# Two-layer trunk: gated FFNs around an attention, GLA and SGU mixer

A Trainium2 kernel in Tile, and a series of changes to it. Each change is traced through the code, then its result is given.

The kernel runs two layers over 256 tokens, held as two 128-row tiles in `xt`; each layer is a gated FFN, a mixing phase (softmax attention, gated linear attention and a spatial gating unit) and a second gated FFN. Activations and weights are split into a high and a low F32R part, and `mm3` sums three products of these parts into PSUM. SBUF tiles and the eight PSUM banks are allocated once and reused through rings, views and alternating banks. Each helper records an `Op` in `Plan`, whose `hist` turns overlapping reads and writes of a tensor into dependencies, with PSUM tracked per bank and 32-partition quadrant. `issue` then emits the ops in an order drawn from modelled costs, taking an op only after all its dependencies have been emitted.

## The inputs

The reference program's inputs, by name, type and shape:

~~~text
x: float32 [1, 256, 1024]
ffn1_norm: float32 [2, 1024]
ffn1_w_gate: float32 [2, 1024, 2816]
ffn1_w_up: float32 [2, 1024, 2816]
ffn1_w_down: float32 [2, 2816, 1024]
mix_norm: float32 [2, 1024]
w_in: float32 [2, 1024, 2320]
attn_q_norm: float32 [2, 64]
attn_k_norm: float32 [2, 64]
attn_sinks: float32 [2, 8]
sgu_v_norm: float32 [2, 256]
sgu_w: float32 [2, 4, 128, 128]
sgu_b: float32 [2, 4, 128]
gla_w_gate_up: float32 [2, 16, 256]
gla_b_gate: float32 [2, 256]
gla_out_norm: float32 [2, 64]
w_out: float32 [2, 1024, 1024]
ffn2_norm: float32 [2, 1024]
ffn2_w_gate: float32 [2, 1024, 2816]
ffn2_w_up: float32 [2, 1024, 2816]
ffn2_w_down: float32 [2, 2816, 1024]
~~~

## The kernel

This version passes the check below.

~~~python
from contextlib import ExitStack
import concourse.bass as bass
import concourse.tile as tile
from concourse import mybir
from concourse.masks import make_identity
from concourse._compat import with_exitstack
F32 = mybir.dt.float32
F32R = mybir.dt.float32r
BF16 = mybir.dt.bfloat16
U32 = mybir.dt.uint32
AF = mybir.ActivationFunctionType
ALU = mybir.AluOpType
AX = mybir.AxisListType
ENG = mybir.EngineType
P = 128
D = 1024
KC = D // P
DFF = 2816
FB = 256
NJ = DFF // FB
L = 2
EPS = 1e-6
NEG = -1e30
W_IN = (512, 272, 512, 512, 512)
UW = 1024
RAW_BUFS = 4
HL_BUFS = 10
class Op:
    __slots__ = ("eng", "cost", "call", "deps", "succ", "rank", "bulk", "index", "end", "left", "ready")
    def __init__(self, eng, cost, call, bulk, index):
        self.eng, self.cost, self.call, self.bulk, self.index = eng, cost, call, bulk, index
        self.deps, self.succ, self.rank, self.end, self.ready = set(), [], 0.0, 0.0, 0.0
class Plan:
    LAT = 0.15
    SLACK = 0.5
    DMA_LAT = 2.0
    def __init__(self, nc):
        self.nc = nc
        self.ops = []
        self.hist = {}
        self.psum = set()
        self.last_bulk = None
    def _region(self, ap):
        t = ap.tensor.name
        dims = [tuple(x) for x in ap.ap]
        row, parts = dims[0]
        first, off = divmod(ap.offset, row)
        size = 2 if ap.dtype == BF16 else 4
        pm = 0
        for q in range(first // 32, (first + parts - 1) // 32 + 1):
            pm |= 1 << q
        if t in self.psum:
            return t, pm, 1
        spans = [(off, 1)]
        for step, n in sorted(dims[1:], key=lambda d: d[0]):
            if step == 0 or n == 1:
                continue
            out = []
            for a, w in spans:
                if step <= w:
                    out.append((a, w + step * (n - 1)))
                else:
                    out.extend((a + i * step, w) for i in range(n))
            spans = out
        fm = 0
        for a, w in spans:
            a, b = a * size // 32, ((a + w) * size - 1) // 32
            fm |= ((1 << (b - a + 1)) - 1) << a
        return t, pm, fm
    def add(self, eng, cost, call, writes, reads, bulk=False, after=()):
        op = Op(eng, cost, call, bulk, len(self.ops))
        for ap, w in [(a, True) for a in writes] + [(a, False) for a in reads]:
            t, pm, fm = self._region(ap)
            bank = t in self.psum
            kept = []
            for entry in self.hist.get(t, ()):
                o, p2, f2, w2 = entry
                hit = pm & p2 and fm & f2
                if o is not op and ((hit and (w or w2)) or (bank and o.eng != eng)):
                    op.deps.add(o)
                if not (w and o is not op and hit and p2 & ~pm == 0 and f2 & ~fm == 0):
                    kept.append(entry)
            kept.append((op, pm, fm, w))
            self.hist[t] = kept
        op.deps.update(after)
        if bulk:
            if self.last_bulk is not None:
                op.deps.add(self.last_bulk)
            self.last_bulk = op
        self.ops.append(op)
        return op
    def _space(self, *aps):
        return any(a.tensor.name in self.psum for a in aps)
    def mm(self, out, lhsT, rhs, start=True, stop=True, bulk=False):
        n = rhs.free_size()
        cost = n / 2400.0 + 0.012 if lhsT.dtype == F32R else 4 * n / 2400.0 + 0.005
        return self.add("PE", cost, lambda: self.nc.tensor.matmul(out, lhsT, rhs, start=start, stop=stop),
                        [out], [lhsT, rhs], bulk)
    def turn(self, out, in_, ident):
        return self.add("PE", 0.056 if in_.dtype == F32R else 0.109, lambda: self.nc.tensor.transpose(out=out, in_=in_, identity=ident),
                        [out], [in_, ident])
    def act(self, out, in_, func=AF.Copy, scale=1.0, bias=0.0, accum=None, extra=0.0, after=()):
        cost = ((61 if self._space(in_) else 112) + out.free_size()) / 1200.0 + extra
        reads, writes, kw = [in_], [out], {}
        for name, v in (("scale", scale), ("bias", bias)):
            if not isinstance(v, float):
                reads.append(v)
                cost += 0.093
        if accum is not None:
            writes.append(accum)
            kw["accum_out"] = accum
            cost += 0.093
        if func != AF.Copy:
            kw["bias"] = bias
        if func == AF.Copy and isinstance(scale, float) and scale == 1.0:
            call = lambda: self.nc.scalar.copy(out=out, in_=in_)
        else:
            call = lambda: self.nc.scalar.activation(out=out, in_=in_, func=func, scale=scale, **kw)
        return self.add("ACT", cost, call, writes, reads, after=after)
    def vec(self, name, after=(), **kw):
        aps = {k: v for k, v in kw.items() if hasattr(v, "tensor")}
        writes = [v for k, v in aps.items() if k in ("out", "accum_out")]
        reads = [v for k, v in aps.items() if k not in ("out", "accum_out")]
        n = max(v.free_size() for v in aps.values())
        psum = self._space(*aps.values())
        if name in ("tensor_scalar", "tensor_copy") and not psum:
            n //= 2
        cost = ((62 if psum else 66) + n) / 960.0
        cost += 0.063 * any(k.startswith("scalar") for k in aps)
        return self.add("DVE", cost, lambda: getattr(self.nc.vector, name)(**kw), writes, reads, after=after)
    def power(self, out, in0, in1):
        return self.add("POOL", 0.3 + 0.165 * out.free_size(),
                        lambda: self.nc.gpsimd.tensor_tensor(out=out, in0=in0, in1=in1, op=ALU.pow), [out], [in0, in1])
    def pool(self, cost, call, writes, reads=()):
        return self.add("POOL", cost, call, writes, reads)
    def load(self, out, in_):
        nbytes = out.free_size() * out.partition_size() * 4
        return self.add("DMA", max(0.1, nbytes / 360e3), lambda: self.nc.sync.dma_start(out=out, in_=in_), [out], [])
    def load_small(self, out, in_):
        return self.add("ACT", 0.1, lambda: self.nc.scalar.dma_start(out=out, in_=in_), [out], [])
    def store(self, out, in_, queue):
        eng, dma = (("DMA", self.nc.sync), ("ACT", self.nc.scalar))[queue]
        return self.add(eng, 0.1, lambda: dma.dma_start(out=out, in_=in_), [], [in_])
    def _lat(self, a, b):
        if a.eng == "DMA":
            return self.DMA_LAT + (self.SLACK if b.eng == "PE" else 0.0)
        if a.eng == b.eng:
            return 0.0 if a.eng == "PE" else 0.05
        return self.LAT + (self.SLACK if b.eng == "PE" else 0.0)
    def issue(self):
        for op in self.ops:
            op.left = len(op.deps)
            for d in op.deps:
                d.succ.append(op)
        for op in reversed(self.ops):
            op.rank = op.cost + max((self._lat(op, s) + s.rank for s in op.succ), default=0.0)
        engines = ("PE", "ACT", "DVE", "POOL", "DMA")
        free = dict.fromkeys(engines, 0.0)
        waiting = {e: [] for e in engines}
        for op in self.ops:
            if op.left == 0:
                waiting[op.eng].append(op)
        todo = len(self.ops)
        while todo:
            best = None
            for e in engines:
                if not waiting[e]:
                    continue
                t = max(free[e], min(o.ready for o in waiting[e]))
                if best is None or t < best[0]:
                    best = (t, e)
            t, e = best
            op = max((o for o in waiting[e] if o.ready <= t), key=lambda o: (not o.bulk, o.rank, -o.index))
            waiting[e].remove(op)
            op.call()
            free[e] = op.end = t + op.cost
            todo -= 1
            for s in op.succ:
                s.ready = max(s.ready, op.end + self._lat(op, s))
                s.left -= 1
                if s.left == 0:
                    waiting[s.eng].append(s)
        self.total = max(free.values())
@with_exitstack
def hybrid_trunk(ctx: ExitStack, tc: tile.TileContext, x_in, norms, w_gu1, w_d1, w_in, w_out,
                 w_gu2, w_d2, pcol, prow, sgu_wT, gla_wg, out):
    nc = tc.nc
    pl = Plan(nc)
    sb = ctx.enter_context(tc.tile_pool(name="sb", bufs=1))
    ps = ctx.enter_context(tc.tile_pool(name="ps", bufs=1, space=bass.MemoryType.PSUM))
    def tile_(name, *shape, dtype=F32, rows=P):
        return sb.tile([rows] + list(shape), dtype, tag=name, name=name)
    class Ring:
        def __init__(self, name, n, *shape, dtype=F32):
            self.tiles = [tile_(f"{name}{i}", *shape, dtype=dtype) for i in range(n)]
            self.i = -1
        def __call__(self):
            self.i += 1
            return self.tiles[self.i % len(self.tiles)]
    banks = {}
    for name in ("acc0", "acc1", "acc2", "acc3", "gu0", "gu1", "tr0", "tr1"):
        banks[name] = ps.tile([P, 512], F32, tag=name, name=name)
        pl.psum.add(banks[name].tensor.name)
    turns = {"gu": 0, "tr": 0}
    wide_turn = [0]
    def bank(kind):
        if kind == "wide":
            wide_turn[0] += 1
            return banks[("gu0", "tr0", "gu1", "tr1")[wide_turn[0] % 4]]
        if kind in turns:
            turns[kind] ^= 1
            return banks[f"{kind}{turns[kind]}"]
        return banks[kind]
    def cut(ap, pattern, **kw):
        return ap.rearrange(pattern, **kw)
    def spread(ap, shape):
        return ap.unsqueeze(len(ap.shape)).broadcast_to(shape)
    ident, ident_r = tile_("ident", P), tile_("ident_r", P, dtype=F32R)
    mhalf = tile_("mhalf", 8)
    amask = tile_("amask", 2, P)
    tri, upp, bdm = tile_("tri", P), tile_("upp", P), tile_("bdm", P)
    gcol = tile_("gcol", 3 * L, KC)
    xt = [tile_(f"x{t}", D) for t in range(2)]
    hx = tile_("hx", KC, 2, 2 * P, dtype=F32R)
    hT = [[hx[:, :, i, t * P:(t + 1) * P] for i in range(2)] for t in range(2)]
    ones, R = tile_("ones", P), tile_("R", 2 * P)
    mix_a = [tile_(f"ma{i}", 2, 4, P, dtype=F32R) for i in range(2)]
    mix_b = [cut(hT[1][i], "p (t c) q -> p t c q", t=2) for i in range(2)]
    q_hl = tile_("q_hl", 8, 2, 64, dtype=F32R)
    a_third = [cut(cut(q_hl[:, 4 * i:4 * i + 4], "p h a d -> p (h a d)"), "p (t f q) -> p t f q", t=2, f=2)
               for i in range(2)]
    uv = tile_("uv", 2, 512)
    vn = uv[:, :, 256:512]
    E = [cut(cut(uv, "p t c -> p (t c)"), "p (h k q) -> p h k q", h=8, k=1), tile_("e1", 8, 2, P)]
    flat = cut(E[1], "p h k q -> p (h k q)")
    acts = [flat[:, i * FB:(i + 1) * FB] for i in range(4)]
    gates_ = [flat[:, (4 + i) * FB:(5 + i) * FB] for i in range(2)]
    zs = [flat[:, i * 512:(i + 1) * 512] for i in range(4)]
    hg = Ring("hg", 2, 4, P)
    junk = cut(E[0], "p h k q -> p (h k q)").bitcast(BF16)[:, 0:D]
    raws = Ring("raw", RAW_BUFS, UW)
    his, los = Ring("wh", HL_BUFS, UW, dtype=F32R), Ring("wl", HL_BUFS, UW, dtype=F32R)
    rings = {}
    def small(name, n, depth=4):
        if name not in rings:
            rings[name] = Ring(name, depth, n)
        return rings[name]()
    col, row = tile_("col", 6), tile_("row", 328)
    sinks, og, vg = row[:, 0:8], row[:, 8:72], row[:, 72:328]
    wg = tile_("wg", 256, rows=17)
    wsT = tile_("wsT", 4, P)
    kT = [tile_(f"kT{i}", 2, 2, P, dtype=F32R) for i in range(2)]
    kgain = tile_("kgain", 1)
    lrT = tile_("lrT", 2, P, rows=17)
    v_pad = tile_("v_pad", 2, 2, 4, 64)
    kst = tile_("kst", 3, 256)
    attnT = tile_("attnT", 2, 2, 2, P)
    qn_ring = Ring("qn", 1, 8, 64)
    va = [tile_(f"va{t}", P) for t in range(2)]
    lr = [tile_(f"lr{t}", 16) for t in range(2)]
    kn = [tile_(f"kn{t}", 2, 2, 64) for t in range(2)]
    glog = tile_("glog", 2, 256)
    ep, em = tile_("ep", 2, 2, P), tile_("em", 2, 2, P)
    dec = tile_("dec", 2, 2, 2)
    qk = [tile_(f"qk{t}", 512) for t in range(2)]
    cg = tile_("cg", 2, 256)
    S = tile_("S", 3, 2, P)
    t2 = Ring("t2", 3, 512)
    class Unit:
        def __init__(self, src, width):
            self.src, self.width, self.h = src, width, None
        def split(self):
            w = self.width
            raw, self.h, self.l = raws(), his(), los()
            pl.load(raw[:, :w], self.src)
            pl.act(self.h[:, :w], raw[:, :w])
            for a, b in ((0, w // 2), (w // 2, w)):
                pl.vec("tensor_tensor", out=self.l[:, a:b], in0=raw[:, a:b], in1=self.h[:, a:b].bitcast(F32),
                       op=ALU.subtract)
    def units_of(src, width, n):
        return [Unit(src[:, i * width:(i + 1) * width], width) for i in range(n)]
    def ready(units):
        for u in units:
            if u.h is None:
                u.split()
    g = nc.gpsimd
    def select(t, pattern, base, mult, cmp, fill):
        pl.pool(0.3, lambda: g.affine_select(out=t, in_=t, pattern=pattern, base=base, channel_multiplier=mult,
                                             compare_op=cmp, fill=fill), [t], [t])
    def fill(t, v):
        pl.pool(0.1 + t.free_size() / 1100.0, lambda: g.memset(t, v), [t])
    pl.pool(0.5, lambda: make_identity(nc, ident), [ident])
    pl.vec("tensor_copy", out=ident_r, in_=ident)
    fill(mhalf, -0.5)
    fill(ones, 1.0)
    pl.load_small(gcol, norms)
    for t in range(2):
        for n in range(2):
            s = slice(n * 512, (n + 1) * 512)
            pl.load(xt[t][:, s], x_in[t * P:(t + 1) * P, s])
    def constants():
        fill(lrT, 1.0)
        for t in (v_pad, kst, attnT, amask, bdm):
            fill(t, 0.0)
        select(amask[:, 0, :], [[1, P]], 0, -1, ALU.is_gt, NEG)
        select(amask[:, 1, :], [[-1, P]], 0, 1, ALU.is_ge, NEG)
        fill(tri, 1.0 / 16.0)
        fill(tri[0:64, 64:128], 0.0)
        select(tri, [[1, P]], 0, -1, ALU.is_ge, 0.0)
        fill(upp, 1.0 / 16.0)
        fill(upp[64:128, 0:64], 0.0)
        select(upp, [[-1, P]], 0, 1, ALU.is_gt, 0.0)
        fill(bdm[0:64, 0:64], 1.0)
        fill(bdm[64:128, 64:128], 1.0)
    rstd = [None, None]
    last_silu = [None]
    def rsqrt_mean(name, n, ssum, scale):
        v = small("v" + name, n)
        pl.vec("tensor_scalar", out=v, in0=ssum, scalar1=scale, scalar2=EPS, op0=ALU.mult, op1=ALU.add)
        r = small("r" + name, n)
        pl.power(r, v, mhalf[:, :n])
        return r
    def split_psum(hi, lo, src):
        pl.act(hi, src)
        pl.vec("tensor_tensor", out=lo, in0=src, in1=hi.bitcast(F32), op=ALU.subtract)
    def mm3(dst, ah, al, wh, wl, start, stop):
        for i, (lhs, rhs) in enumerate(((ah, wh), (ah, wl), (al, wh))):
            pl.mm(dst, lhs, rhs, start=start and i == 0, stop=stop and i == 2, bulk=True)
    def residual(t, acc, scale, step):
        for c in range(0, D, step):
            s = slice(c, c + step)
            pl.vec("scalar_tensor_tensor", out=xt[t][:, s], in0=acc[c // 512][:, c % 512:c % 512 + step],
                   scalar=scale, in1=xt[t][:, s], op0=ALU.mult, op1=ALU.add)
    def norm(t, i):
        hi, lo = hT[t]
        for n in range(2):
            s = slice(4 * n, 4 * n + 4)
            tr = cut(bank("tr"), "p (k q) -> p k q", k=4)
            for k in range(4):
                pl.turn(tr[:, k, :], xt[t][:, (4 * n + k) * P:(4 * n + k + 1) * P], ident)
            h = hg()
            pl.vec("tensor_tensor", out=h, in0=tr, in1=spread(gcol[:, i, s], [P, 4, P]), op=ALU.mult)
            pl.act(hi[:, s, :], h)
            pl.vec("tensor_tensor", out=lo[:, s, :], in0=h, in1=hi[:, s, :].bitcast(F32), op=ALU.subtract)
        ss = small("ss1", 1)
        pl.act(junk, xt[t], AF.Square, accum=ss)
        rstd[t] = rsqrt_mean("n", 1, ss, 1.0 / D)
    def ffn_phase(l, gu, dn):
        acc = [[banks["acc0"], banks["acc1"]], [banks["acc2"], banks["acc3"]]]
        g_units = [units_of(gu[l, j], UW, 4) for j in range(NJ)]
        z_turn = [2]
        d_units = [units_of(dn[l, j], UW, 2) for j in range(NJ)]
        act_tiles = {}
        aT = [[cut(mix_a[i][:, s], "p (t f) q -> p t f q", t=2) for i in range(2)] for s in range(2)] + [a_third]
        def gate_up(j, t):
            o = bank("gu")
            hi, lo = hT[t]
            for kc in range(KC):
                u = g_units[j][kc // 2]
                s = slice((kc % 2) * 512, (kc % 2) * 512 + 512)
                mm3(o, hi[:, kc, :], lo[:, kc, :], u.h[:, s], u.l[:, s], kc == 0, kc == KC - 1)
            sg, a = gates_[t], acts[2 * (j % 2) + t]
            pl.act(sg, o[:, 0:FB], AF.Silu, scale=rstd[t], extra=1.283 if j == 0 and t == 0 else 0.0)
            last_silu[0] = pl.ops[-1]
            pl.vec("scalar_tensor_tensor", out=a, in0=o[:, FB:2 * FB], scalar=rstd[t], in1=sg,
                   op0=ALU.mult, op1=ALU.mult)
            act_tiles[j, t] = a
        def row_scale():
            b = bank("tr")
            d = hg()
            for t in range(2):
                pl.vec("tensor_scalar", out=d[:, t, :], in0=ident, scalar1=rstd[t], scalar2=None, op0=ALU.mult)
                pl.mm(b[:, t * P:(t + 1) * P], ones, d[:, t, :])
            pl.act(R, b[:, 0:2 * P])
        def gate_up_turned(j, b):
            z = zs[z_turn[0] % 4]
            z_turn[0] += 1
            for i in range(2):
                u, o = g_units[j][2 * b + i], bank("wide")
                for kc in range(KC):
                    c = slice(kc * P, (kc + 1) * P)
                    pl.mm(o, u.h[:, c], hx[:, kc], start=kc == 0, stop=False, bulk=True)
                    pl.mm(o[:, 256:512], u.l[:, c], hx[:, kc, 0, :], start=False, stop=kc == KC - 1, bulk=True)
                pl.act(z[:, i * 256:(i + 1) * 256], o[:, 256:512])
                pl.vec("tensor_tensor", out=z[:, i * 256:(i + 1) * 256], in0=o[:, 0:256],
                       in1=z[:, i * 256:(i + 1) * 256], op=ALU.add)
            z2 = cut(z, "p (i q) -> p i q", i=2)
            pl.vec("tensor_tensor", out=z2, in0=z2, in1=R.unsqueeze(1).broadcast_to([P, 2, 256]), op=ALU.mult)
            pl.act(z[:, 0:256], z[:, 0:256], AF.Silu)
            last_silu[0] = pl.ops[-1]
            a = z[:, 256:512]
            pl.vec("tensor_tensor", out=a, in0=a, in1=z[:, 0:256], op=ALU.mult)
            hi, lo = (x[:, :, b, :] for x in aT[j % 3])
            split_psum(hi, lo, cut(a, "p (t q) -> p t q", t=2))
        def turn_act(j):
            tr = cut(bank("tr"), "p (t f q) -> p t f q", t=2, f=2)
            for t in range(2):
                for f in range(2):
                    pl.turn(tr[:, t, f, :], act_tiles[j, t][:, f * P:(f + 1) * P], ident)
            split_psum(aT[j % 3][0], aT[j % 3][1], tr)
        def down(j, t):
            hi, lo = aT[j % 3]
            for f, n in ((0, 0), (1, 0), (0, 1), (1, 1)):
                u = d_units[j][f]
                s = slice(n * 512, (n + 1) * 512)
                mm3(acc[t][n], hi[:, t, f, :], lo[:, t, f, :], u.h[:, s], u.l[:, s],
                    j == 0 and f == 0, j == NJ - 1 and f == 1)
        ready(g_units[0])
        gate_up(0, 0)
        gate_up(0, 1)
        row_scale()
        turn_act(0)
        for j in range(1, NJ):
            ready(g_units[j])
            gate_up_turned(j, 0)
            gate_up_turned(j, 1)
            ready(d_units[j - 1])
            down(j - 1, 0)
            if j < NJ - 2:
                down(j - 1, 1)
            elif j == NJ - 1:
                down(j - 2, 1)
        ready(d_units[NJ - 1])
        def finish_a():
            down(NJ - 1, 0)
            return acc[0]
        def finish_b():
            down(NJ - 2, 1)
            down(NJ - 1, 1)
            return acc[1]
        return finish_a, finish_b, 0.5
    def mix_phase(l):
        pl.load(col, pcol[l])
        pl.load(row, prow[l].partition_broadcast(P))
        pl.vec("tensor_tensor", out=kgain, in0=col[:, 0:1], in1=col[:, 1:2], op=ALU.mult)
        pl.load(wg, gla_wg[l])
        pl.load(wsT, sgu_wT[l])
        select(wsT, [[0, 4], [1, P]], 0, -1, ALU.is_ge, 0.0)
        off, i_units = 0, []
        for n in W_IN:
            us = []
            for s in (2, 2, 2, 2) if n == 512 else (3, 3, 2):
                us.append((Unit(w_in[l, :, off:off + s * n], s * n), s))
                off += s * n
            i_units.append(us)
        o_units = units_of(w_out[l], D, KC)
        def proj(i, t, name):
            n = W_IN[i]
            ready([u for u, _ in i_units[i]])
            o = banks[name]
            hi, lo = hT[t]
            kc = 0
            for u, s in i_units[i]:
                for q in range(s):
                    c = slice(q * n, (q + 1) * n)
                    mm3(o[:, :n], hi[:, kc, :], lo[:, kc, :], u.h[:, c], u.l[:, c], kc == 0, kc == KC - 1)
                    kc += 1
            return o
        def group_rs(src, n, scale=1.0):
            sq = cut(t2()[:, :n * 64], "p (g c) -> p g c", c=64)
            pl.act(sq, src, AF.Square, scale=scale)
            ssum = small(f"ss{n}", n)
            pl.vec("tensor_reduce", out=ssum, in_=sq, axis=AX.X, op=ALU.add)
            return rsqrt_mean(f"g{n}", n, ssum, 1.0 / 64)
        def queries(t, o):
            o = cut(o, "p (h d) -> p h d", d=64)
            r = group_rs(o, 8, rstd[t])
            rr = small("rr8", 8)
            pl.vec("tensor_scalar", out=rr, in0=r, scalar1=rstd[t], scalar2=None, op0=ALU.mult)
            qn = qn_ring()
            pl.vec("tensor_tensor", out=qn, in0=o, in1=spread(rr, [P, 8, 64]), op=ALU.mult)
            pl.act(q_hl[:, :, 0, :], qn)
            pl.vec("tensor_tensor", out=q_hl[:, :, 1, :], in0=qn, in1=q_hl[:, :, 0, :].bitcast(F32), op=ALU.subtract)
            for i in range(2):
                b = bank("tr")
                tr = cut(b.bitcast(F32R), "p (c q) -> p c q", c=4)
                for c in range(4):
                    pl.turn(tr[:, c, :], cut(q_hl[:, 4 * i + c], "p a d -> p (a d)"), ident_r)
                dst, src = mix_a[i][:, t], cut(b, "p (c q) -> p c q", c=4)
                if i == 0:
                    pl.act(dst, src)
                else:
                    pl.vec("tensor_copy", out=dst, in_=src)
        def keys_values(t, o):
            pl.vec("tensor_scalar", out=lr[t], in0=o[:, 256:272], scalar1=rstd[t], scalar2=None, op0=ALU.mult)
            ko = cut(o[:, 0:128], "p (h d) -> p h d", d=64)
            r = group_rs(ko, 2, rstd[t])
            rr = small("rr2", 2)
            pl.vec("tensor_scalar", out=rr, in0=r, scalar1=rstd[t], scalar2=None, op0=ALU.mult)
            pl.vec("tensor_tensor", out=kn[t], in0=ko.unsqueeze(2).broadcast_to([P, 2, 2, 64]),
                   in1=rr.unsqueeze(2).unsqueeze(3).broadcast_to([P, 2, 2, 64]), op=ALU.mult)
            pl.act(va[t], o[:, 128:256], scale=rstd[t])
            tr = cut(bank("tr"), "p (c q) -> p c q", c=4)
            pl.turn(tr[0:16, 2, :], lr[t], ident)
            for g in range(2):
                pl.turn(tr[:, g, :], cut(kn[t][:, g], "p a d -> p (a d)"), ident)
            pl.vec("tensor_copy", out=lrT[0:16, t, :], in_=tr[0:16, 2, :])
            pl.act(kT[0][:, :, t, :], tr[:, 0:2, :], scale=kgain)
            pl.vec("scalar_tensor_tensor", out=kT[1][:, :, t, :], in0=tr[:, 0:2, :], scalar=kgain,
                   in1=kT[0][:, :, t, :].bitcast(F32), op0=ALU.mult, op1=ALU.subtract)
        def decay():
            z = cut(bank("gu"), "p (t c) -> p t c", t=2)
            for t in range(2):
                pl.mm(z[:, t, :], lrT[:, t, :], wg)
            a = cut(t2(), "p (t c) -> p t c", t=2)
            load = pl.add("ACT", 1.283, lambda: nc.scalar.preload_act_table_set("natural_log_exp_and_others"),
                          [], [], after=[last_silu[0]])
            pl.act(a, z, AF.Abs, after=[load])
            pl.act(a, a, AF.Exp, scale=-1.0)
            pl.act(a, a, AF.Ln, bias=1.0)
            pl.vec("scalar_tensor_tensor", out=glog, in0=z, scalar=0.0, in1=a, op0=ALU.min, op1=ALU.subtract)
            bT = cut(bank("gu"), "p (t r c) -> p t r c", t=2, r=2)
            for t in range(2):
                for p in range(2):
                    pl.mm(bT[:, t, p, :], glog[:, t, p * P:(p + 1) * P], tri)
            pl.act(ep, bT, AF.Exp)
            pl.act(em, bT, AF.Exp, scale=-1.0)
            bl = cut(bank("gu"), "p (t c) -> p t c", t=2)
            for t in range(2):
                pl.mm(bl[:, t, :], upp, glog[:, t, :])
            pl.act(kst[0:64, 0:3:2, :], bl[0:64], AF.Exp)
            pl.act(kst[64:128, 1, :], bl[64:128, 0], AF.Exp)
            pl.vec("tensor_copy", out=dec, in_=ep[:, :, :, 63::64])
        def gla_qk(t, o):
            pl.act(qk[t], o, scale=rstd[t])
            tr = cut(bank("tr"), "p (c q) -> p c q", c=4)
            for c in range(4):
                pl.turn(tr[:, c, :], qk[t][:, c * P:(c + 1) * P], ident)
            pl.vec("scalar_tensor_tensor", out=ep[:, t], in0=tr[:, 0:2, :], scalar=0.125, in1=ep[:, t],
                   op0=ALU.mult, op1=ALU.mult)
            pl.vec("tensor_tensor", out=em[:, t], in0=tr[:, 2:4, :], in1=em[:, t], op=ALU.mult)
            for c in range(2 - t):
                s = slice(64 * c, 64 * c + 64)
                n = 2 * t + c
                pl.vec("tensor_tensor", out=kst[s, n, :], in0=qk[t][s, 256:512], in1=kst[s, n, :], op=ALU.mult)
        def gla_scores():
            for par in range(2):
                s = slice(64 * par, 64 * par + 64)
                sc = cut(bank("gu"), "p (c q) -> p c q", c=4)
                for t in range(2):
                    for p in range(2):
                        pl.mm(sc[:, 2 * t + p, :], em[s, t, p, :], ep[s, t, p, :])
                dst = cut(attnT[:, par], "p t r c -> p (t r) c")
                mask = tri.bitcast(U32).unsqueeze(1).broadcast_to([P, 4, P])
                pl.add("DVE", 0.6, lambda dst=dst, mask=mask, sc=sc: nc.vector.copy_predicated(dst, mask, sc),
                       [dst], [mask, sc])
        def gla_vg(t, o):
            pl.act(v_pad[:, t, :, 0:4:3, :], cut(o[:, 0:256], "p (r a e) -> p r a e", r=2, a=2), scale=rstd[t])
            pl.vec("tensor_scalar", out=cg[:, t, :], in0=o[:, 256:512], scalar1=rstd[t], scalar2=None, op0=ALU.mult)
        def gla_state():
            d0 = cut(bank("gu"), "p (c r e) -> p c r e", c=2, r=2)
            for c in range(2):
                for p in range(2):
                    pl.mm(d0[:, c, p, :], kst[:, c, p * P:(p + 1) * P], v_pad[:, 0, p, 0:4:3, :])
            pl.vec("tensor_tensor", out=cut(S[:, 0:2], "p c r e -> p (c r) e"), in0=cut(d0, "p c r e -> p (c r) e"),
                   in1=bdm.unsqueeze(1).broadcast_to([P, 4, P]), op=ALU.mult)
            d1 = cut(bank("gu")[:, 0:256], "p (r e) -> p r e", r=2)
            for p in range(2):
                pl.mm(d1[:, p, :], kst[:, 2, p * P:(p + 1) * P], v_pad[:, 1, p, 0:4:3, :])
            pl.vec("tensor_tensor", out=S[:, 2], in0=d1, in1=bdm.unsqueeze(1).broadcast_to([P, 2, P]), op=ALU.mult)
            for n in (1, 2):
                for p in range(2):
                    pl.vec("scalar_tensor_tensor", out=S[:, n, p, :], in0=S[:, n - 1, p, :],
                           scalar=dec[:, n // 2, p, n % 2:n % 2 + 1], in1=S[:, n, p, :], op0=ALU.mult, op1=ALU.add)
        def gla_out():
            o = cut(bank("gu"), "p (t r e) -> p t r e", t=2, r=2)
            for t in range(2):
                for p in range(2):
                    for par in range(2):
                        if par == 1:
                            for c in range(2):
                                n = 2 * t + c
                                if n > 0:
                                    s = slice(64 * c, 64 * c + 64)
                                    pl.mm(o[s, t, p, :], ep[:, t, p, s], S[:, n - 1, p, :], start=False, stop=False)
                        pl.mm(o[:, t, p, :], attnT[:, par, t, p, :], v_pad[:, t, p, 2 * par:2 * par + 2, :],
                              start=par == 0, stop=par == 1)
            o8 = cut(o, "p t r (a e) -> p (t r a) e", a=2)
            r = group_rs(o8, 8)
            on = qn_ring()
            pl.vec("tensor_tensor", out=on, in0=o8, in1=spread(r, [P, 8, 64]), op=ALU.mult)
            return on
        def out_gate(after):
            th = cut(t2(), "p (t c) -> p t c", t=2)
            pl.act(th, cg, AF.Tanh, scale=0.5, after=after)
            pl.vec("scalar_tensor_tensor", out=cg, in0=th, scalar=1.0, in1=cg, op0=ALU.add, op1=ALU.mult)
            c8 = cut(cg, "p t (h e) -> p (t h) e", e=64)
            pl.vec("scalar_tensor_tensor", out=c8, in0=c8, scalar=0.5,
                   in1=og.unsqueeze(1).broadcast_to([P, 8, 64]), op0=ALU.mult, op1=ALU.mult)
        def gla_turn(on):
            pl.vec("tensor_tensor", out=on, in0=on, in1=cut(cg, "p t (h e) -> p (t h) e", e=64), op=ALU.mult)
            tr = cut(bank("tr"), "p (t r q) -> p t r q", t=2, r=2)
            for t in range(2):
                for p in range(2):
                    pl.turn(tr[:, t, p, :], on[:, 4 * t + 2 * p:4 * t + 2 * p + 2, :], ident)
            split_psum(mix_b[0][:, :, 0:2, :], mix_b[1][:, :, 0:2, :], tr)
        def scores(t):
            km = slice(0, 2) if t else slice(1, 2)
            mx = small("mx", 8, 2)
            for b in range(4):
                sc = cut(bank("gu"), "p (h k q) -> p h k q", h=2, k=2)
                for g in range(2):
                    h = 2 * b + g
                    q = mix_a[h // 4][:, t, h % 4, :]
                    for i in range(2):
                        pl.mm(sc[:, g], q, kT[i][:, g] if t else kT[i][:, :, 0, :], start=i == 0, stop=i == 1)
                for g in range(2):
                    h = 2 * b + g
                    pl.vec("tensor_tensor_reduce", out=E[t][:, h], in0=sc[:, g] if t else sc[:, g, g:g + 1],
                           in1=amask[:, km, :], scale=1.0, scalar=-3.0e38, op0=ALU.add, op1=ALU.max,
                           accum_out=mx[:, h:h + 1])
            return mx
        def softmax(t, mx):
            m, nm, es, sm, ri = (small(x, 8, 2) for x in ("m", "nm", "es", "sm", "ri"))
            pl.vec("scalar_tensor_tensor", out=m, in0=mx, scalar=0.125, in1=sinks, op0=ALU.mult, op1=ALU.max)
            pl.vec("tensor_scalar", out=nm, in0=m, scalar1=-1.0, scalar2=None, op0=ALU.mult)
            pl.vec("tensor_tensor", out=es, in0=sinks, in1=m, op=ALU.subtract)
            pl.act(es, es, AF.Exp)
            for h in range(8):
                pl.act(E[t][:, h], E[t][:, h], AF.Exp, scale=0.125, bias=nm[:, h:h + 1], accum=sm[:, h:h + 1])
            last = pl.ops[-1]
            pl.vec("tensor_tensor", out=sm, in0=sm, in1=es, op=ALU.add)
            pl.vec("reciprocal", out=ri, in_=sm)
            for h in range(8):
                pl.vec("tensor_scalar", out=E[t][:, h], in0=E[t][:, h], scalar1=ri[:, h:h + 1], scalar2=None,
                       op0=ALU.mult)
            return last
        def values(t):
            av = cut(banks["acc3"], "p (c q) -> p c q", c=4)
            kbs = (0, 1) if t else (0,)
            for i in kbs:
                for g in range(2):
                    tr = cut(bank("tr"), "p (c q) -> p c q", c=4)
                    for c in range(4):
                        pl.turn(tr[:, c, :], E[t][:, 2 * c + g, i, :], ident)
                    pT = hg()
                    if g == 0:
                        pl.act(pT, tr)
                    else:
                        pl.vec("tensor_copy", out=pT, in_=tr)
                    pl.mm(av[64 * g:64 * g + 64], va[i][:, 64 * g:64 * g + 64], pT, start=i == 0, stop=i == kbs[-1])
            split_psum(mix_a[0][:, t], mix_a[1][:, t], av)
        def sgu_in(t, o, after):
            pl.act(uv[:, t, :], o, AF.Gelu_apprx_tanh, scale=rstd[t], extra=0.0 if t else 1.283, after=after)
            v4 = cut(vn[:, t, :], "p (g c) -> p g c", c=64)
            r = group_rs(v4, 4)
            pl.vec("tensor_tensor", out=v4, in0=v4, in1=spread(r, [P, 4, 64]), op=ALU.mult)
            pl.vec("tensor_tensor", out=vn[:, t, :], in0=vn[:, t, :], in1=vg, op=ALU.mult)
        def sgu_out():
            s4 = cut(bank("gu"), "p (g t c) -> p g t c", g=4, t=2)
            for g in range(4):
                pl.mm(s4[:, g], wsT[:, g, :], vn[:, :, 64 * g:64 * g + 64])
            y = cut(t2(), "p (t c) -> p t c", t=2)
            for g in range(4):
                c = slice(64 * g, 64 * g + 64)
                pl.vec("scalar_tensor_tensor", out=y[:, :, c], in0=s4[:, g], scalar=col[:, 2 + g:3 + g],
                       in1=uv[:, :, c], op0=ALU.add, op1=ALU.mult)
            tr = cut(bank("tr"), "p (t r q) -> p t r q", t=2, r=2)
            for t in range(2):
                for p in range(2):
                    pl.turn(tr[:, t, p, :], y[:, t, p * P:(p + 1) * P], ident)
            split_psum(mix_b[0][:, :, 2:4, :], mix_b[1][:, :, 2:4, :], tr)
        queries(0, proj(0, 0, "acc0"))
        queries(1, proj(0, 1, "acc1"))
        keys_values(0, proj(1, 0, "acc2"))
        keys_values(1, proj(1, 1, "acc0"))
        decay()
        mx = scores(0)
        softmax(0, mx)
        gla_qk(0, proj(2, 0, "acc3"))
        gla_qk(1, proj(2, 1, "acc1"))
        mx = scores(1)
        gla_scores()
        values(0)
        last_exp = softmax(1, mx)
        gla_vg(0, proj(3, 0, "acc2"))
        gla_vg(1, proj(3, 1, "acc0"))
        gla_state()
        on = gla_out()
        values(1)
        sgu_in(0, proj(4, 0, "acc1"), [last_exp])
        sgu_in(1, proj(4, 1, "acc2"), [last_exp])
        out_gate([last_exp])
        gla_turn(on)
        sgu_out()
        acc = [[banks["acc0"], banks["acc1"]], [banks["acc3"], banks["acc2"]]]
        def out_chunk(c, t):
            ready([o_units[c]])
            m = mix_a if c < 4 else mix_b
            u = o_units[c]
            for n in range(2):
                s = slice(n * 512, (n + 1) * 512)
                mm3(acc[t][n], m[0][:, t, c % 4, :], m[1][:, t, c % 4, :], u.h[:, s], u.l[:, s], c == 0, c == KC - 1)
        for t in range(2):
            for c in range(4):
                out_chunk(c, t)
        for c in range(4, 6):
            out_chunk(c, 0)
        def finish_a():
            for c in range(6, 8):
                out_chunk(c, 0)
            return acc[0]
        def finish_b():
            for c in range(4, 8):
                out_chunk(c, 1)
            return acc[1]
        return finish_a, finish_b, 1.0
    for t in range(2):
        norm(t, 0)
    n_norm = 0
    for l in range(L):
        for kind in range(3):
            if kind == 1:
                fa, fb, sc = mix_phase(l)
            else:
                fa, fb, sc = ffn_phase(l, *((w_gu1, w_d1) if kind == 0 else (w_gu2, w_d2)))
            n_norm += 1
            if n_norm == 1:
                constants()
            for t, f in enumerate((fa, fb)):
                acc = f()
                if n_norm < 3 * L:
                    residual(t, acc, sc, 512)
                    norm(t, n_norm)
                else:
                    residual(t, acc, sc, 256)
                    for n in range(4):
                        s = slice(n * 256, (n + 1) * 256)
                        pl.store(out[t * P:(t + 1) * P, s], xt[t][:, s], n % 2)
    with tc.manual_schedule(engines={ENG.PE, ENG.Activation, ENG.DVE, ENG.Pool, ENG.SP}):
        pl.issue()
def _layout(inp):
    import numpy as np
    a = {k: np.ascontiguousarray(v) for k, v in inp.items()}
    def tiles(w):
        return np.ascontiguousarray(w)
    def gate_up(g, u):
        gu = np.stack([g.reshape(L, KC, P, NJ, FB), u.reshape(L, KC, P, NJ, FB)], axis=4)
        first = gu[:, :, :, :1].transpose(0, 3, 2, 1, 4, 5).reshape(L, 1, P, KC * 2 * FB)
        rest = gu[:, :, :, 1:].reshape(L, KC, P, NJ - 1, 2, 2, P).transpose(0, 3, 2, 5, 4, 1, 6)
        return np.concatenate([first, rest.reshape(L, NJ - 1, P, KC * 2 * FB)], axis=1)
    def down(w):
        return tiles(w.reshape(L, NJ, 2, P, D).transpose(0, 1, 3, 2, 4)).reshape(L, NJ, P, 2 * D)
    w = a["w_in"]
    aq = w[:, :, 0:512].reshape(L, D, 2, 4, 64).transpose(0, 1, 3, 2, 4).reshape(L, D, 512)
    kvl = np.concatenate([w[:, :, 512:768], w[:, :, 2304:2320]], axis=2)
    groups = [aq, kvl, w[:, :, 1280:1792], w[:, :, 1792:2304], w[:, :, 768:1280]]
    w_in = np.concatenate(
        [g.reshape(L, KC, P, g.shape[2]).transpose(0, 2, 1, 3).reshape(L, P, -1) for g in groups], axis=2)
    w = a["w_out"]
    att = w[:, 0:512].reshape(L, 2, 4, 64, D).transpose(0, 2, 1, 3, 4).reshape(L, 512, D)
    wo = np.concatenate([att, w[:, 768:1024], w[:, 512:768]], axis=1)
    w_out = wo.reshape(L, KC, P, D).transpose(0, 2, 1, 3).reshape(L, P, KC * D)
    norms = np.stack([a["ffn1_norm"], a["mix_norm"], a["ffn2_norm"]], axis=1)
    norms = norms.reshape(3 * L, KC, P).transpose(2, 0, 1)
    qg, kg = a["attn_q_norm"], a["attn_k_norm"]
    pcol = np.concatenate([np.concatenate([qg, qg], axis=1)[:, :, None], np.concatenate([kg, kg], axis=1)[:, :, None],
                           a["sgu_b"].transpose(0, 2, 1)], axis=2)
    sinks = a["attn_sinks"].reshape(L, 2, 4).transpose(0, 2, 1).reshape(L, 8)
    prow = np.concatenate([sinks, a["gla_out_norm"], a["sgu_v_norm"]], axis=1)
    wsT = a["sgu_w"].transpose(0, 3, 1, 2)
    wg = np.concatenate([a["gla_w_gate_up"], a["gla_b_gate"][:, None, :]], axis=1)
    return [
        ("x", a["x"].reshape(256, D)),
        ("norms", norms),
        ("w_gu1", gate_up(a["ffn1_w_gate"], a["ffn1_w_up"])),
        ("w_d1", down(a["ffn1_w_down"])),
        ("w_in", w_in),
        ("w_out", w_out),
        ("w_gu2", gate_up(a["ffn2_w_gate"], a["ffn2_w_up"])),
        ("w_d2", down(a["ffn2_w_down"])),
        ("pcol", pcol),
        ("prow", prow),
        ("sgu_wT", wsT),
        ("gla_wg", wg),
    ]
def kernel(**inputs):
    import numpy as np
    import concourse.bacc as bacc
    from concourse.bass_utils import run_bass_kernel_spmd
    nc = bacc.Bacc("TRN2", target_bir_lowering=False, num_devices=1)
    arrays, args = {}, []
    for name, v in _layout(inputs):
        v = np.ascontiguousarray(v)
        arrays[f"in_{name}"] = v
        args.append(nc.dram_tensor(f"in_{name}", v.shape, mybir.dt.from_np(v.dtype), kind="ExternalInput").ap())
    args.append(nc.dram_tensor("out", (256, D), F32, kind="ExternalOutput").ap())
    with tile.TileContext(nc) as tc:
        hybrid_trunk(tc, *args)
    r = run_bass_kernel_spmd(nc, [arrays], core_ids=[0])
    return r.results[0]["out"].reshape(1, 256, D)
~~~

## The check

Each version is built for the chip and then run in the instruction-level simulator with its race detector on. The run must end, and the outputs must be finite and agree with the reference within bounds. A version can fail by a data race (a PSUM bank conflict among them), a semaphore race, a deadlock, NaN or inf, wrong values, a read of memory that it has not written, or a refusal by the build. The simulator fills memory that was never written with NaN and refuses most reads of bytes that still belong to an earlier tile. Tile gives a tile its slot at its first write; tiles of one tag take their slots in the order in which the code first writes them, while other ready work may be reordered; a deadlock over slots is found when the kernel is built.

## Change 1, to the kernel above

~~~diff
--- before.py
+++ after.py
@@ -93,7 +93,7 @@
         return any(a.tensor.name in self.psum for a in aps)
     def mm(self, out, lhsT, rhs, start=True, stop=True, bulk=False):
         n = rhs.free_size()
-        cost = n / 2400.0 + 0.012 if lhsT.dtype == F32R else 4 * n / 2400.0 + 0.005
+        cost = n / 2400.0 + 0.003 if lhsT.dtype == F32R else 4 * n / 2400.0 + 0.005
         return self.add("PE", cost, lambda: self.nc.tensor.matmul(out, lhsT, rhs, start=start, stop=stop),
                         [out], [lhsT, rhs], bulk)
     def turn(self, out, in_, ident):
@@ -202,11 +202,7 @@
         banks[name] = ps.tile([P, 512], F32, tag=name, name=name)
         pl.psum.add(banks[name].tensor.name)
     turns = {"gu": 0, "tr": 0}
-    wide_turn = [0]
     def bank(kind):
-        if kind == "wide":
-            wide_turn[0] += 1
-            return banks[("gu0", "tr0", "gu1", "tr1")[wide_turn[0] % 4]]
         if kind in turns:
             turns[kind] ^= 1
             return banks[f"{kind}{turns[kind]}"]
@@ -235,7 +231,6 @@
     flat = cut(E[1], "p h k q -> p (h k q)")
     acts = [flat[:, i * FB:(i + 1) * FB] for i in range(4)]
     gates_ = [flat[:, (4 + i) * FB:(5 + i) * FB] for i in range(2)]
-    zs = [flat[:, i * 512:(i + 1) * 512] for i in range(4)]
     hg = Ring("hg", 2, 4, P)
     junk = cut(E[0], "p h k q -> p (h k q)").bitcast(BF16)[:, 0:D]
     raws = Ring("raw", RAW_BUFS, UW)
@@ -292,7 +287,6 @@
     pl.pool(0.5, lambda: make_identity(nc, ident), [ident])
     pl.vec("tensor_copy", out=ident_r, in_=ident)
     fill(mhalf, -0.5)
-    fill(ones, 1.0)
     pl.load_small(gcol, norms)
     for t in range(2):
         for n in range(2):
@@ -348,7 +342,6 @@
     def ffn_phase(l, gu, dn):
         acc = [[banks["acc0"], banks["acc1"]], [banks["acc2"], banks["acc3"]]]
         g_units = [units_of(gu[l, j], UW, 4) for j in range(NJ)]
-        z_turn = [2]
         d_units = [units_of(dn[l, j], UW, 2) for j in range(NJ)]
         act_tiles = {}
         aT = [[cut(mix_a[i][:, s], "p (t f) q -> p t f q", t=2) for i in range(2)] for s in range(2)] + [a_third]
@@ -365,33 +358,6 @@
             pl.vec("scalar_tensor_tensor", out=a, in0=o[:, FB:2 * FB], scalar=rstd[t], in1=sg,
                    op0=ALU.mult, op1=ALU.mult)
             act_tiles[j, t] = a
-        def row_scale():
-            b = bank("tr")
-            d = hg()
-            for t in range(2):
-                pl.vec("tensor_scalar", out=d[:, t, :], in0=ident, scalar1=rstd[t], scalar2=None, op0=ALU.mult)
-                pl.mm(b[:, t * P:(t + 1) * P], ones, d[:, t, :])
-            pl.act(R, b[:, 0:2 * P])
-        def gate_up_turned(j, b):
-            z = zs[z_turn[0] % 4]
-            z_turn[0] += 1
-            for i in range(2):
-                u, o = g_units[j][2 * b + i], bank("wide")
-                for kc in range(KC):
-                    c = slice(kc * P, (kc + 1) * P)
-                    pl.mm(o, u.h[:, c], hx[:, kc], start=kc == 0, stop=False, bulk=True)
-                    pl.mm(o[:, 256:512], u.l[:, c], hx[:, kc, 0, :], start=False, stop=kc == KC - 1, bulk=True)
-                pl.act(z[:, i * 256:(i + 1) * 256], o[:, 256:512])
-                pl.vec("tensor_tensor", out=z[:, i * 256:(i + 1) * 256], in0=o[:, 0:256],
-                       in1=z[:, i * 256:(i + 1) * 256], op=ALU.add)
-            z2 = cut(z, "p (i q) -> p i q", i=2)
-            pl.vec("tensor_tensor", out=z2, in0=z2, in1=R.unsqueeze(1).broadcast_to([P, 2, 256]), op=ALU.mult)
-            pl.act(z[:, 0:256], z[:, 0:256], AF.Silu)
-            last_silu[0] = pl.ops[-1]
-            a = z[:, 256:512]
-            pl.vec("tensor_tensor", out=a, in0=a, in1=z[:, 0:256], op=ALU.mult)
-            hi, lo = (x[:, :, b, :] for x in aT[j % 3])
-            split_psum(hi, lo, cut(a, "p (t q) -> p t q", t=2))
         def turn_act(j):
             tr = cut(bank("tr"), "p (t f q) -> p t f q", t=2, f=2)
             for t in range(2):
@@ -405,21 +371,20 @@
                 s = slice(n * 512, (n + 1) * 512)
                 mm3(acc[t][n], hi[:, t, f, :], lo[:, t, f, :], u.h[:, s], u.l[:, s],
                     j == 0 and f == 0, j == NJ - 1 and f == 1)
-        ready(g_units[0])
-        gate_up(0, 0)
-        gate_up(0, 1)
-        row_scale()
-        turn_act(0)
-        for j in range(1, NJ):
+        for j in range(NJ):
             ready(g_units[j])
-            gate_up_turned(j, 0)
-            gate_up_turned(j, 1)
-            ready(d_units[j - 1])
-            down(j - 1, 0)
-            if j < NJ - 2:
-                down(j - 1, 1)
-            elif j == NJ - 1:
-                down(j - 2, 1)
+            gate_up(j, 0)
+            if j > 0:
+                turn_act(j - 1)
+            gate_up(j, 1)
+            if j > 0:
+                ready(d_units[j - 1])
+                down(j - 1, 0)
+                if j < NJ - 2:
+                    down(j - 1, 1)
+                elif j == NJ - 1:
+                    down(j - 2, 1)
+        turn_act(NJ - 1)
         ready(d_units[NJ - 1])
         def finish_a():
             down(NJ - 1, 0)
@@ -736,9 +701,7 @@
         return np.ascontiguousarray(w)
     def gate_up(g, u):
         gu = np.stack([g.reshape(L, KC, P, NJ, FB), u.reshape(L, KC, P, NJ, FB)], axis=4)
-        first = gu[:, :, :, :1].transpose(0, 3, 2, 1, 4, 5).reshape(L, 1, P, KC * 2 * FB)
-        rest = gu[:, :, :, 1:].reshape(L, KC, P, NJ - 1, 2, 2, P).transpose(0, 3, 2, 5, 4, 1, 6)
-        return np.concatenate([first, rest.reshape(L, NJ - 1, P, KC * 2 * FB)], axis=1)
+        return tiles(gu.transpose(0, 3, 2, 1, 4, 5)).reshape(L, NJ, P, KC * 2 * FB)
     def down(w):
         return tiles(w.reshape(L, NJ, 2, P, D).transpose(0, 1, 3, 2, 4)).reshape(L, NJ, P, 2 * D)
     w = a["w_in"]
~~~

The change computes every gate/up block through `gate_up` and `turn_act`, deletes `row_scale` and `gate_up_turned`, and lays all gate/up weights out in one form. Two things are to be checked: whether each `acts` and `aT` buffer keeps its block until `turn_act` or the delayed `down` has read it, and whether the new weight layout matches the slices `gate_up` takes for every `j`.

`gate_up(j, t)` writes `acts[2 * (j % 2) + t]`, so block j uses one pair of slices and block j+1 the other. `turn_act(j - 1)` is traced in iteration j, before `gate_up(j + 1, 0)` reuses its pair, and `hist` on `e1` orders that write after the read. `gates_` starts at column 1024 of `flat`, past the 1024 columns of `acts`.

`turn_act(j)` fills `aT[j % 3]`. With NJ = 11, iterations 1 to 8 trace both `down` calls of blocks 0 to 7. Block 8 (buffer 2) is finished in iteration 10 by `down(j - 2, 1)`. Blocks 9 (buffer 0) and 10 (buffer 1) finish in `finish_a` and `finish_b`. The three late blocks occupy three different buffers. Between `d_units[8]` and `down(8, 1)` only 6 units are split, against 10 ring slots.

The transpose gives axes (L, NJ, P, KC, 2, FB), so each block row is 8 × 512 columns: chunk `kc` has gate in 0:256 and up in 256:512. `g_units[j][kc // 2]` with offset `(kc % 2) * 512` selects exactly that slice for every j.

Verdict: it passes the check.

Result: the version passed the check.

## Change 2, on top of change 1

~~~diff
--- before.py
+++ after.py
@@ -202,7 +202,11 @@
         banks[name] = ps.tile([P, 512], F32, tag=name, name=name)
         pl.psum.add(banks[name].tensor.name)
     turns = {"gu": 0, "tr": 0}
+    wide_turn = [0]
     def bank(kind):
+        if kind == "wide":
+            wide_turn[0] += 1
+            return banks[("gu0", "tr0", "gu1", "tr1")[wide_turn[0] % 4]]
         if kind in turns:
             turns[kind] ^= 1
             return banks[f"{kind}{turns[kind]}"]
@@ -217,9 +221,7 @@
     tri, upp, bdm = tile_("tri", P), tile_("upp", P), tile_("bdm", P)
     gcol = tile_("gcol", 3 * L, KC)
     xt = [tile_(f"x{t}", D) for t in range(2)]
-    hx = tile_("hx", KC, 2, 2 * P, dtype=F32R)
-    hT = [[hx[:, :, i, t * P:(t + 1) * P] for i in range(2)] for t in range(2)]
-    ones, R = tile_("ones", P), tile_("R", 2 * P)
+    hT = [[tile_(f"h{t}{i}", KC, P, dtype=F32R) for i in range(2)] for t in range(2)]
     mix_a = [tile_(f"ma{i}", 2, 4, P, dtype=F32R) for i in range(2)]
     mix_b = [cut(hT[1][i], "p (t c) q -> p t c q", t=2) for i in range(2)]
     q_hl = tile_("q_hl", 8, 2, 64, dtype=F32R)
~~~

The change replaces `hx` with four separate tiles in `hT`, drops `ones` and `R`, and restores the "wide" case of `bank`. Two things are to be checked: whether no remaining code refers to `hx`, `ones` or `R`, and whether `mix_b`, now viewing the whole tiles of `hT[1]`, is written only after the projections have read them.

In the version it starts from, `gate_up` and `proj` take their operands as `hi[:, kc, :]` and `lo[:, kc, :]` from `hT[t]`, and `norm` writes `hi[:, s, :]` and `lo[:, s, :]`. `hx` occurs only in the two lines that define it and `hT`; `ones` and `R` occur only in their own definition. All three can go. Each new tile is `[P, 8, 128]`, the shape of the old view, under its own tag `h00` to `h11`. `bank` gets its "wide" branch back, but the calls ask for "gu" and "tr".

`mix_b` splits the 8 chunks of `hT[1][i]` into t = 2 by c = 4. The five `proj(i, 1, ...)` calls read these chunks, the last being `proj(4, 1, "acc2")`. `gla_turn` then writes chunks 0, 1, 4, 5 through `mix_b`, and `sgu_out` writes 2, 3, 6, 7; both are traced later. `_region` keys on `ap.tensor.name`, which view and tile share, so each write depends on the matmuls that read its chunks. `norm(1, n_norm)` refills `hT[1]` after `finish_b` has traced the last reads of `mix_b`.

Verdict: it passes the check.

Result: the version passed the check.

## Change 3, to the kernel above

~~~diff
--- before.py
+++ after.py
@@ -299,6 +299,7 @@
             s = slice(n * 512, (n + 1) * 512)
             pl.load(xt[t][:, s], x_in[t * P:(t + 1) * P, s])
     def constants():
+        fill(ones, 1.0)
         fill(lrT, 1.0)
         for t in (v_pad, kst, attnT, amask, bdm):
             fill(t, 0.0)
@@ -348,7 +349,7 @@
     def ffn_phase(l, gu, dn):
         acc = [[banks["acc0"], banks["acc1"]], [banks["acc2"], banks["acc3"]]]
         g_units = [units_of(gu[l, j], UW, 4) for j in range(NJ)]
-        z_turn = [2]
+        z_turn = [0]
         d_units = [units_of(dn[l, j], UW, 2) for j in range(NJ)]
         act_tiles = {}
         aT = [[cut(mix_a[i][:, s], "p (t f) q -> p t f q", t=2) for i in range(2)] for s in range(2)] + [a_third]
@@ -409,10 +410,11 @@
         gate_up(0, 0)
         gate_up(0, 1)
         row_scale()
-        turn_act(0)
         for j in range(1, NJ):
             ready(g_units[j])
             gate_up_turned(j, 0)
+            if j == 1:
+                turn_act(0)
             gate_up_turned(j, 1)
             ready(d_units[j - 1])
             down(j - 1, 0)
~~~

The change adds a second fill of `ones` in `constants`, starts `z_turn` at 0, and moves `turn_act(0)` between the two `gate_up_turned` calls of block 1. Two things are to be checked: whether `ones` holds 1.0 whenever `row_scale` reads it, and whether `acts[0]` and `acts[1]` still hold block 0 when `turn_act(0)` reads them, given the `zs` slices of `flat`.

`fill(ones, 1.0)` still stands in the setup, traced before the first `row_scale`, whose `pl.mm(..., ones, ...)` depends on it through `hist`. `constants()` is called after the first `ffn_phase` has been traced. Its second fill waits for those matmuls and writes 1.0 again, so `ones` is 1.0 at every read.

`gate_up(0, t)` stores block 0 in `acts[0]` and `acts[1]`, columns 0:256 and 256:512 of `flat`. With `z_turn = [0]`, the call `gate_up_turned(1, 0)` takes `zs[0]`, which is `flat[:, 0:512]`: both slices. It writes all 512 columns, leaving the Silu of block 1's first gate half in 0:256 and that half's product in 256:512.

`turn_act(0)` is now traced after that call. `hist` puts the `z` writes after the `acts` writes and the transposes after the `z` writes, so in every issue order `aT[0]` receives block 1 data, transposed although it was already laid out feature by token. `down(0, 0)` and `down(0, 1)` multiply it by block 0's down weights, in all four FFN phases. Everything read was written, so the run ends with wrong sums.

Verdict: it gives wrong values.

Result: the version gave wrong values.

~~~text
output 0 (1, 256, 1024): relative error 8.947e-01 (under 2e-2 is asked for); farthest at (0, 192, 220): -86.42937469482422 for 45.41731643676758
~~~

## Change 4, on top of change 1

~~~diff
--- before.py
+++ after.py
@@ -217,9 +217,7 @@
     tri, upp, bdm = tile_("tri", P), tile_("upp", P), tile_("bdm", P)
     gcol = tile_("gcol", 3 * L, KC)
     xt = [tile_(f"x{t}", D) for t in range(2)]
-    hx = tile_("hx", KC, 2, 2 * P, dtype=F32R)
-    hT = [[hx[:, :, i, t * P:(t + 1) * P] for i in range(2)] for t in range(2)]
-    ones, R = tile_("ones", P), tile_("R", 2 * P)
+    hT = [[tile_(f"h{t}{i}", KC, P, dtype=F32R) for i in range(2)] for t in range(2)]
     mix_a = [tile_(f"ma{i}", 2, 4, P, dtype=F32R) for i in range(2)]
     mix_b = [cut(hT[1][i], "p (t c) q -> p t c q", t=2) for i in range(2)]
     q_hl = tile_("q_hl", 8, 2, 64, dtype=F32R)
~~~

The change replaces the single tile `hx` with four separate tiles in `hT` and removes the tiles `ones` and `R`. Two things are to be checked: whether `mix_b`, rearranged from the tiles of `hT[1]`, keeps its shape and its ordering against the reads of `hT[1]`, and whether no remaining instruction uses `hx`, `ones` or `R`.

`hT[1][i]` is now a tile of shape `[P, 8, 128]`, and `"p (t c) q -> p t c q"` with t = 2 gives `[P, 2, 4, 128]`, the shape that the old strided view gave. `gla_turn` writes `mix_b[...][:, :, 0:2, :]`, chunks 0, 1, 4 and 5, and `sgu_out` writes `2:4`, chunks 2, 3, 6 and 7. Both are traced after `proj(4, 1, "acc2")`, the last projection reading `hT[1]`. View and tile share one `tensor.name`, so `add` finds those reads in `hist` and makes each write depend on them. `out_chunk` reads `mix_b` for c = 4 to 7, and `norm(1, n_norm)` is traced only after `finish_b`, so the next refill waits for these reads.

In the version it starts from, the definition of `hT` is the one use of `hx`, and the matmuls of `gate_up` and `proj` take `hi[:, kc, :]` or `lo[:, kc, :]` from `hT`. `ones` and `R` are allocated but appear in no recorded op. The four tiles hold 4 × 1024 floats per partition, the 8 × 2 × 256 of `hx`, under four separate tags.

Verdict: it passes the check.

Result: the version passed the check.

## Change 5, on top of change 4

~~~diff
--- before.py
+++ after.py
@@ -699,7 +699,9 @@
         return np.ascontiguousarray(w)
     def gate_up(g, u):
         gu = np.stack([g.reshape(L, KC, P, NJ, FB), u.reshape(L, KC, P, NJ, FB)], axis=4)
-        return tiles(gu.transpose(0, 3, 2, 1, 4, 5)).reshape(L, NJ, P, KC * 2 * FB)
+        first = gu[:, :, :, :1].transpose(0, 3, 2, 1, 4, 5).reshape(L, 1, P, KC * 2 * FB)
+        rest = gu[:, :, :, 1:].reshape(L, KC, P, NJ - 1, 2, 2, P).transpose(0, 3, 2, 5, 4, 1, 6)
+        return np.concatenate([first, rest.reshape(L, NJ - 1, P, KC * 2 * FB)], axis=1)
     def down(w):
         return tiles(w.reshape(L, NJ, 2, P, D).transpose(0, 1, 3, 2, 4)).reshape(L, NJ, P, 2 * D)
     w = a["w_in"]
~~~

The change makes the host function `gate_up` in `_layout` keep one layout for block 0 and use another, split into 128-column groups, for later blocks. Two things are to be checked: whether the concatenated array keeps the shape and block order that `g_units` slices, and whether each 512-column slice read by the kernel's `gate_up` holds chunk `kc`'s gate columns then up columns for every `j`.

`first` has shape (L, 1, P, 4096). `rest` is transposed to (L, 10, P, 2, 2, 8, 128) and reshaped to (L, 10, P, 4096). Joined on axis 1 they give (L, 11, P, 4096) in block order, so `g_units` still cuts each block into four units of 1024 columns, all of them real weights.

For block 0 a unit holds two chunks, each with 256 gate columns and then 256 up columns. For j from 1 to 10 the column order is feature half, gate or up, chunk, 128 features. Unit 0 is therefore the first gate half for all eight input chunks, unit 1 the first up half, unit 2 the second gate half and unit 3 the second up half.

The kernel's `gate_up` still reads `g_units[j][kc // 2]` at `(kc % 2) * 512` for every j. At `kc` = 0 it multiplies input chunk 0 by the gate weights of chunks 0 to 3; at `kc` = 2 it multiplies chunk 2 by up weights, summed into the same `o`. `o[:, 0:FB]` is no gate and `o[:, FB:2 * FB]` no up projection, so ten of eleven blocks in every FFN are wrong.

Verdict: it gives wrong values.

Result: the version gave wrong values.

~~~text
output 0 (1, 256, 1024): relative error 1.397e+00 (under 2e-2 is asked for); farthest at (0, 88, 864): 88.34239196777344 for -88.99824523925781
~~~
